# A change to a kernel

A Trainium2 kernel in raw Bass. Each change is traced through the code before it is run; then its result is given, and at the end why.

## The inputs

From the reference program:

~~~python
D_MODEL = 1024
BATCH = 1
SEQ = 1024
DEPTH = 2
N_EVEN = (DEPTH + 1) // 2
N_ODD = DEPTH // 2
MLA_HEADS = 8
MLA_NOPE = 64
MLA_ROPE = 32
MLA_V = 64
MLA_Q_RANK = 256
MLA_KV_RANK = 128
MLA_COLS = MLA_Q_RANK + MLA_KV_RANK + MLA_ROPE
MLA_SCALE = (MLA_NOPE + MLA_ROPE) ** -0.5
Q_BLOCK = 128
GDN_HEADS = 8
GDN_DK = 64
GDN_DV = 64
GDN_CONV = 4
GDN_CHUNK = 64
GDN_QKV = GDN_HEADS * (2 * GDN_DK + GDN_DV)
GDN_COLS = GDN_QKV + 2 * GDN_HEADS + GDN_HEADS * GDN_DV
HY_IN = MLA_COLS + GDN_COLS
HY_MIX = MLA_HEADS * MLA_V + GDN_HEADS * GDN_DV
RET_HEADS = 8
RET_DK = D_MODEL // RET_HEADS
RET_DV = 2 * D_MODEL // RET_HEADS
RET_CHUNK = 128
RET_IN = RET_HEADS * (2 * RET_DK + 2 * RET_DV)
RET_MIX = RET_HEADS * RET_DV
N_GROUPS = 4
EXPERTS_PER_GROUP = 8
N_EXPERTS = N_GROUPS * EXPERTS_PER_GROUP
TOP_K_IN_GROUP = 2
EXPERT_FF = 512
MOE_BLOCK = 128
ROPE_BASE = 10000.0
LN_EPS = 1e-5
RMS_EPS = 1e-6
DEEPNORM_ALPHA = (2.0 * DEPTH) ** 0.25
N_MOD = 6
~~~

The reference program's inputs, by name, type and shape:

~~~text
x: float32 [1, 1024, 1024]
c: float32 [1, 1024]
positions: int32 [1, 1024]
ada_w: float32 [2, 1024, 6144]
ada_b: float32 [2, 6144]
ln_mix_g: float32 [2, 1024]
ln_mix_b: float32 [2, 1024]
ln_ffn_g: float32 [2, 1024]
ln_ffn_b: float32 [2, 1024]
hy_w_in: float32 [1, 1024, 2480]
mla_q_norm: float32 [1, 256]
mla_w_uq: float32 [1, 256, 768]
mla_kv_norm: float32 [1, 128]
mla_w_ukv: float32 [1, 128, 1024]
gdn_conv_w: float32 [1, 4, 1536]
gdn_a_log: float32 [1, 8]
gdn_dt_bias: float32 [1, 8]
gdn_norm: float32 [1, 64]
hy_w_out: float32 [1, 1024, 1024]
ret_w_in: float32 [1, 1024, 6144]
ret_gn_g: float32 [1, 2048]
ret_gn_b: float32 [1, 2048]
ret_w_out: float32 [1, 2048, 1024]
moe_w_group: float32 [2, 1024, 4]
moe_b_group: float32 [2, 4]
moe_w_expert: float32 [2, 1024, 32]
moe_b_expert: float32 [2, 32]
moe_w_gate: float32 [2, 32, 1024, 512]
moe_w_up: float32 [2, 32, 1024, 512]
moe_w_down: float32 [2, 32, 512, 1024]
~~~

## The kernel

This version passes the check below. Parts that the changes do not touch are left out, as marked.

~~~python
import math
from contextlib import ExitStack
import numpy as np
import concourse.bass as bass
from concourse import mybir
from concourse.alu_op_type import AluOpType as ALU
P = 128
D = 1024
T = 1024
NT = T // P
KD = D // P
DEPTH = 2
NMOD = 6
# ... lines 14 to 17 left out
HEADS = 8
QR, KVR, ROPE, NOPE, VD = 256, 128, 32, 64, 64
QD = NOPE + ROPE
MLA_COLS = QR + KVR + ROPE
MLA_SCALE = QD ** -0.5
GD = 64
# ... lines 24 to 27 left out
RDK, RDV = 128, 256
RET_MIX = HEADS * RDV
NG, EPG = 4, 8
NE = NG * EPG
FF = 512
PAIRS = 2 * T
NBLK = PAIRS // P + NE
QUAD = 4
NFREQ = RDK // 2
NVEC = DEPTH * NMOD
FIRST = 2
# ... lines 39 to 43 left out
class Chain:
    def __init__(self, eng, sem, base=0):
        self.eng, self.sem, self.base, self.n = eng, sem, base, 0
# ... lines 47 to 52 left out
class Program:
    def __init__(self, nc, io):
        self.nc, self.io = nc, io
        self.keep = ExitStack()
        self.stages, self.left, self.cleared = 0, [], []
    def sb(self, ctx, name, shape, dt=F32):
        return ctx.enter_context(self.nc.sbuf_tensor(name, shape, dt))
    def ps(self, ctx, name, shape, dt=F32):
        return ctx.enter_context(self.nc.psum_tensor(name, shape, dt))
    def sems(self, ctx, tag, *names):
        while self.cleared and self.cleared[0][0] < self.stages:
            for h in self.cleared.pop(0)[1]:
                self.nc.release_semaphore(h)
# ... lines 66 to 71 stand in the diff
            self.nc.clear_and_free_semaphores(list(self.left))
            self.cleared.append((self.stages, [self.nc.alloc_semaphore(f"cleared_{n}", num=n) for n in nums]))
            self.left.clear()
    def stage(self, ctx):
# ... lines 76 to 79 left out
        return ctx.enter_context(self.nc.Block())
def ada_panel(io, v, kk):
    layer, m = v // NMOD, v % NMOD
    return io["ada_w"][layer, kk * P:(kk + 1) * P, m * D:(m + 1) * D]
def constants(g, x):
    nc, io = g.nc, g.io
    k = g.keep
    g.ident = g.sb(k, "ident", [P, P])
    g.ones = g.sb(k, "ones", [P, P])
    g.upto = g.sb(k, "upto", [P, P])
    g.before = g.sb(k, "before", [P, P])
# ... lines 91 to 94 left out
    g.cols = g.sb(k, "cols", [P, P])
    g.convw = g.sb(k, "convw", [P, CONV, CT])
    g.mod = g.sb(k, "mod", [P, DEPTH, NMOD, KD])
# ... lines 98 to 100 left out
    with ExitStack() as ctx:
        rows = g.sb(ctx, "rows", [P, P])
# ... lines 103 to 107 left out
        turn = g.sb(ctx, "turn", [P, NT, NFREQ])
# ... lines 109 to 117 left out
        w_in = g.sems(ctx, "c", *[f"w_in{i}" for i in range(FIRST * KD)])
        block = g.stage(ctx)
# ... lines 120 to 178 left out
        def _(dve):
# ... lines 180 to 213 left out
            dve.tensor_tensor(mod_flat[:, 0:FIRST * KD], pm[:, 0:FIRST * KD], g.cols[:, 0:FIRST * KD], ALU.add)\
                .then_inc(added, 1)
            dve.wait_ge(added, 1)
            dve.tensor_scalar(g.mod[:, 0, 1, :], g.mod[:, 0, 1, :], 1.0, None, ALU.add).then_inc(added, 1)
        @block.scalar
        def _(act):
            act.wait_ge(colsok, 1)
            act.activation(g.cact[:, :], g.cols[:, NV:NV + KD], ACT.Silu).then_inc(cactok, 1)
            for n, table in enumerate((g.sin, g.cos)):
                act.wait_ge(rope_arg, n + 1)
# ... lines 224 to 282 stand in the diff
    def __init__(self, g, ctx):
        sb = lambda name, shape: g.sb(ctx, "gd_" + name, shape)
        self.qkvT = sb("qkvT", [P, CT, T])
        self.beta = sb("beta", [P, NT, HEADS])
        self.gcol = sb("gcol", [P, NT, HEADS])
        self.ek = sb("ek", [P, NT, HEADS])
        self.egs = sb("egs", [P, NT, HEADS // 2])
        self.rows_dram = g.nc.dram_tensor("gd_rows", [NT * HEADS, P], F32).ap()
        self.inv_dram = [[g.nc.dram_tensor(f"gd_inv{k}{u}", [P, HEADS * 64], F32).ap() for u in range(2)] for k in range(2)]
        self.low_dram = [g.nc.dram_tensor(f"gd_low{u}", [64, 256], F32).ap() for u in range(2)]
def gdn_convolve(g, o, d):
    nc, io = g.nc, g.io
    w_dram = io["hy_w_in"][0].rearrange("(k p) n -> p k n", p=P)
    H = HEADS
    NQK = 2 * H * GD // P
    with ExitStack() as ctx:
# ... lines 299 to 301 left out
        rn = [g.sb(ctx, f"gc_rn{u}", [P, T]) for u in range(2)]
# ... lines 303 to 309 left out
        rows = g.sb(ctx, "gc_rows", [NT * H, P])
# ... lines 311 to 319 left out
        w_in = g.sems(ctx, "gc", "w_in0", "w_in1")
        block = g.stage(ctx)
# ... lines 322 to 385 left out
        def _(dve):
# ... lines 387 to 406 left out
            def conv(m):
# ... lines 408 to 414 left out
                for back in range(1, CONV):
                    ins = dve.scalar_tensor_tensor(out=a[:, back:], in0=x[:, 0:T - back],
# ... lines 417 to 475 left out
def hybrid_inputs(g, o):
    nc, io = g.nc, g.io
    w_dram = io["hy_w_in"][0].rearrange("(k p) n -> p k n", p=P)
# ... lines 479 to 483 left out
    with ExitStack() as ctx:
# ... lines 485 to 508 left out
        block = g.stage(ctx)
# ... lines 510 to 530 left out
        def _(pe):
            def mod_columns(v):
# ... lines 533 to 536 left out
                if v % NMOD in (3, 4):
                    i = v // NMOD * 2 + v % NMOD - 3
                    pe.wait_ge(b_in, 16 * DEPTH)
                    for n in range(KD):
                        at = ffn_at + i * KD + n
# ... lines 542 to 583 left out
            for t in range(NT):
# ... lines 585 to 592 left out
                for c0, c1 in ((0, 480), (480, 768)):
                    at = 0 if c0 == 0 else 512
# ... lines 595 to 690 left out
    nc, io = g.nc, g.io
    NB = T // P
# ... lines 693 to 709 left out
        pt = [g.ps(ctx, f"at_pt{u}", [P, 512]) for u in range(2)]
        po = [g.ps(ctx, f"at_po{u}", [P, 512]) for u in range(2)]
        (w_in, krok, staged, kd, qd, kok, qok, scored, maxed, probs, turned, pTok, pv, topd, invd, normed, oTd, oTok) = g.sems(
            ctx, "at", "w_in", "krok", "staged", "kd", "qd", "kok", "qok", "scored", "maxed", "probs", "turned", "pTok",
            "pv", "topd", "invd", "normed", "oTd", "oTok")
        block = g.stage(ctx)
        PAIR = HEADS // 2
        @block.sync
        def _(sp):
            sp.dma_start(wk_all[:, :, :], io["mla_w_ukv"][0].rearrange("p (h n) -> p h n", h=HEADS)[:, :, 0:NOPE])\
                .then_inc(w_in, 16)
# ... lines 721 to 833 left out
def delta_rule(g, o, d):
    nc = g.nc
    H, C, B = HEADS, P, 16
    W = H * GD
    with ExitStack() as ctx:
        sb = lambda name, shape, dt=F32: g.sb(ctx, "dr_" + name, shape, dt)
# ... lines 840 to 844 left out
        LT, AT = ring("LT", 3, [P, H, C]), ring("AT", 3, [P, H, C])
        kdec, v = ring("kdec", 4, [P, H, GD]), ring("v", 3, [P, H, GD])
        U, X, XT = ring("U", 2, [64, B, B]), ring("X", 2, [64, B, B]), ring("XT", 2, [64, B, B])
# ... lines 848 to 861 left out
        S = dict(zip(names, g.sems(ctx, "dr", *names)))
        grow_in, h_in, low_out, u_in, inv_out, inv_in = (
            g.sems(ctx, "dr", f"{n}0", f"{n}1") for n in ("grow_in", "h_in", "low_out", "u_in", "inv_out", "inv_in"))
        block = g.stage(ctx)
# ... lines 866 to 1206 left out
        def _(dve):
# ... lines 1208 to 1238 left out
            def key_products(b):
# ... lines 1240 to 1245 left out
                for i in range(2):
                    for m in range(H // 2):
                        h = 2 * m + i
                        ins = dve.scalar_tensor_tensor(out=LT[b % 3][:, h, :], in0=bank[4 + i][:, m * C:(m + 1) * C],
# ... lines 1250 to 1252 left out
            def carried(r):
                wait("kvm", r + 1)
                for m in range(H // 2):
                    ins = dve.scalar_tensor_tensor(out=state[:, m, :], in0=state[:, m, :], scalar=d.egs[:, r, m:m + 1],
# ... lines 1257 to 1276 left out
            def differences(c):
                dve.wait_ge(grow_in[c % 2], 16 * (c // 2 + 1))
                for h in range(H):
                    ins = dve.scalar_tensor_tensor(out=dec[c % 2][:, h, :], in0=dec[c % 2][:, h, :],
# ... lines 1281 to 1308 left out
class Hybrid:
    def __init__(self, g, ctx):
        self.mixT = g.sb(ctx, "mixT0", [P, KD, T])
        self.ab = g.sb(ctx, "gdn_ab", [P, NT, 2 * HEADS])
        self.gate = g.sb(ctx, "gdn_gate", [P, NT, HEADS * GD])
    def attention_inputs(self, g, ctx):
        self.latT = g.sb(ctx, "latT", [P, 3, T])
        self.krT = g.sb(ctx, "krT", [ROPE, T])
# ... lines 1317 to 1324 stand in the diff
        sb = lambda name, shape: g.sb(ctx, f"{tag}_{name}", shape)
        self.gate_b = sb("gate_b", [P, D])
        self.gain_b = sb("gain_b", [P, D])
        self.bias_b = sb("bias_b", [P, D])
        self.diag = sb("diag", [P, KD, P])
        self.x = [sb(f"x{i}", [P, D]) for i in range(self.NX)]
        self.z = [sb(f"z{i}", [P, D]) for i in range(self.NZ)]
        self.stats = sb("stats", [P, NT, 2, 6])
        self.mv = sb("mv", [P, NT, 2])
        self.rstd = sb("rstd", [P, NT])
        self.nmr = sb("nmr", [P, NT])
        names = "rows diagd gated gatec zmul zsum stat moments rooted rstdd nmrd normed gained done stored".split()
        self.S = dict(zip(names, g.sems(ctx, tag, *names)))
        self.x_in = g.sems(ctx, tag, *[f"x_in{i}" for i in range(self.NX)])
    def load_rows(self, sp):
        sp.dma_start(self.gain_b[:, :], self.gain_row.partition_broadcast(P)).then_inc(self.S["rows"], 16)
        sp.dma_start(self.bias_b[:, :], self.bias_row.partition_broadcast(P)).then_inc(self.S["rows"], 16)
    def load_x(self, sp, t):
        if t >= self.NX:
            sp.wait_ge(self.S["zsum"], t - self.NX + 1)
        sp.dma_start(self.x[t % self.NX][:, :], self.x_dram[t * P:(t + 1) * P, :])\
            .then_inc(self.x_in[t % self.NX], 16)
    def store(self, sp, t):
        sp.wait_ge(self.S["done"], t + 1)
        sp.dma_start(self.out_dram[t * P:(t + 1) * P, :], self.z[t % self.NZ][:, :]).then_inc(self.S["stored"], 16)
    def traffic(self, sp):
        for t in range(NT + 3):
            if t < NT:
                self.load_x(sp, t)
            if t == 1:
                self.load_rows(sp)
            if t >= 3:
                self.store(sp, t - 3)
        sp.wait_ge(self.S["stored"], 16 * NT)
    def gate_diag(self, dve):
        for kk in range(KD):
            dve.tensor_scalar(self.diag[:, kk, :], self.g.ident[:, :], self.gate[:, kk:kk + 1], None, ALU.mult)\
                .then_inc(self.S["diagd"], 1)
    def gate_rows(self, pe, banks):
        pe.wait_ge(self.S["diagd"], KD)
        for half in range(2):
            mm = pe.matmul(banks[:, half * 512:(half + 1) * 512], self.g.ones[:, :],
                           self.diag[:, 4 * half:4 * half + 4, :], start=True, stop=True)
        mm.then_inc(self.S["gated"], 1)
    def gate_copy(self, act, banks):
# ... lines 1370 to 1389 stand in the diff
        dve.scalar_tensor_tensor(out=z[:, :], in0=self.x[t % self.NX][:, :], scalar=ALPHA, in1=z[:, :], op0=ALU.mult,
                                 op1=ALU.add).then_inc(S["zsum"], 1)
        dve.wait_ge(S["zsum"], t + 1)
        for half in range(2):
            dve.bn_stats(self.stats[:, t, half, :], z[:, half * 512:(half + 1) * 512]).then_inc(S["stat"], 1)
        dve.wait_ge(S["stat"], 2 * t + 2)
        dve.bn_aggr(self.mv[:, t, :], self.stats[:, t, :, :].rearrange("p a b -> p (a b)")).then_inc(S["moments"], 1)
        dve.wait_ge(S["moments"], 2 * t + 1)
        dve.tensor_scalar(self.rstd[:, t:t + 1], self.mv[:, t, 1:2], LN_EPS, None, ALU.add).then_inc(S["moments"], 1)
    def inverse_root(self, dve, t):
        S, r = self.S, self.rstd[:, t:t + 1]
        dve.wait_ge(S["rooted"], t + 1)
        dve.reciprocal(r, r).then_inc(S["rstdd"], 1)
        dve.wait_ge(S["rstdd"], t + 1)
        dve.scalar_tensor_tensor(out=self.nmr[:, t:t + 1], in0=self.mv[:, t, 0:1], scalar=-1.0, in1=r,
                                 op0=ALU.mult, op1=ALU.mult).then_inc(S["nmrd"], 1)
    def apply_gain(self, dve, t):
        S, z = self.S, self.z[t % self.NZ]
        if t == 0:
            dve.wait_ge(S["rows"], 32)
        dve.wait_ge(S["normed"], t + 1)
# ... lines 1411 to 1425 stand in the diff
            pool.wait_ge(S["rows"], 32)
        pool.wait_ge(S["gained"], t + 1)
        pool.tensor_tensor(z[:, :], z[:, :], self.bias_b[:, :], ALU.add).then_inc(S["done"], 1)
# ... lines 1429 to 1435 stand in the diff
        w_in = g.sems(ctx, tag, *[f"w_in{i}" for i in range(nk // 4)])
        block = g.stage(ctx)
        wr = w.rearrange("(k p) n -> p k n", p=P)
        @block.sync
        def _(sp):
            for c in range(nk // 4):
                sp.dma_start(ws[:, 4 * c:4 * c + 4, :], wr[:, 4 * c:4 * c + 4, :]).then_inc(w_in[c], 16)
            rn.traffic(sp)
        @block.tensor
        def _(pe):
            rn.gate_rows(pe, py[2])
            for t in range(NT):
                if t == 2:
                    pe.wait_ge(rn.S["gatec"], 1)
                if t >= 3:
                    pe.wait_ge(rn.S["zmul"], t - 2)
                for kk in range(nk):
                    for half in range(2):
                        if t == 0 and half == 0 and kk % 4 == 0:
                            pe.wait_ge(w_in[kk // 4], 16)
# ... lines 1456 to 1461 stand in the diff
            rn.vector(dve, proj, py)
        @block.scalar
        def _(act):
            rn.gate_copy(act, py[2])
            rn.scalar(act)
        @block.gpsimd
# ... lines 1468 to 1474 stand in the diff
    QK = 2 * RDK
    W = QK + 2 * RDV
# ... lines 1477 to 1483 stand in the diff
        place = sb("place", [P, 1])
        rate = sb("rate", [P, 2, HEADS])
        decay = sb("decay", [P, 2, HEADS])
        chunk_decay = sb("chunk_decay", [P, HEADS])
        qk = [sb(f"qk{i}", [P, 2, RDK]) for i in range(2)]
        tmp = [sb(f"tmp{i}", [P, 2, HK]) for i in range(2)]
        qkr = [sb(f"qkr{i}", [P, 2, RDK]) for i in range(4)]
        v = [sb(f"v{i}", [P, RDV]) for i in range(4)]
        gate = [sb(f"gate{i}", [P, RDV]) for i in range(4)]
# ... lines 1493 to 1495 left out
        z = [sb(f"z{i}", [P, RDV]) for i in range(4)]
        stats = [sb(f"stats{i}", [P, 6]) for i in range(2)]
        mv = [sb(f"mv{i}", [P, 2]) for i in range(2)]
        rstd = [sb(f"rstd{i}", [P, 1]) for i in range(2)]
        p_qkv = [g.ps(ctx, f"ret_pqkv{i}", [P, 512]) for i in range(2)]
        p_gate = [g.ps(ctx, f"ret_pgate{i}", [P, 512]) for i in range(2)]
        p_turn = g.ps(ctx, "ret_pturn", [P, 512])
        p_scores = g.ps(ctx, "ret_pscores", [P, 512])
        p_out = g.ps(ctx, "ret_pout", [P, 512])
        p_back = g.ps(ctx, "ret_pback", [P, 512])
# ... lines 1506 to 1530 stand in the diff
            for h in range(HEADS):
                pool.memset(rate[:, 0, h:h + 1], lg[h]).then_inc(S["placed"], 1)
                pool.memset(rate[:, 1, h:h + 1], -lg[h]).then_inc(S["placed"], 1)
                pool.memset(chunk_decay[:, h:h + 1], math.exp(RDK * lg[h])).then_inc(S["placed"], 1)
            pool.wait_ge(S["rows"], 32)
            for s in range(STEPS):
                h, zb = s // NT, z[s % 4][:, :]
                pool.wait_ge(S["norms"], after(s))
                pool.tensor_tensor(zb, zb, gain[:, h, :], ALU.mult).then_inc(S["gained"], 1)
                pool.wait_ge(S["gained"], 3 * s + 1)
                pool.tensor_tensor(zb, zb, bias[:, h, :], ALU.add).then_inc(S["gained"], 1)
                pool.wait_ge(S["gained"], 3 * s + 2)
                pool.tensor_tensor(zb, zb, gate[s % 4][:, :], ALU.mult).then_inc(S["gained"], 1)
        @block.tensor
        def _(pe):
# ... lines 1546 to 1561 left out
            def turn(s):
# ... lines 1563 to 1601 left out
        def _(act):
# ... lines 1603 to 1609 left out
            def take(s):
                h, b = s // NT, s % 4
                act.wait_ge(S["qkv"], after(s))
                act.wait_ge(S["roped"], max(6 * (s - 1), 0))
                act.wait_ge(S["out"], before(s - 3))
                act.copy(v[b][:, :], p_qkv[s % 2][:, QK:512])
                for i in range(2):
                    ins = act.activation(qk[s % 2][:, i, :], p_qkv[s % 2][:, i * RDK:(i + 1) * RDK], ACT.Copy,
                                         scale=decay[:, i, h:h + 1])
                ins.then_inc(S["taken"], 1)
# ... lines 1620 to 1651 left out
        def _(dve):
# ... lines 1653 to 1659 left out
            def rope(s):
# ... lines 1661 to 1666 left out
                x1, x2 = x[:, :, 0:HK], x[:, :, HK:RDK]
# ... lines 1668 to 1705 left out
class Routing:
    def __init__(self, g, ctx, tag):
        self.weight = g.sb(ctx, f"{tag}_weight", [P, NT, 2])
        self.gate = g.sb(ctx, f"{tag}_gate", [P, D // 2])
        self.dest = g.sb(ctx, f"{tag}_dest", [P, 2, NBLK], I32)
        self.token = g.sb(ctx, f"{tag}_token", [P, NBLK + QUAD], I32)
        self.full = g.sb(ctx, f"{tag}_full", [1, NBLK], I32)
        self.expert = g.sb(ctx, f"{tag}_expert", [1, NBLK], I32)
        self.used = g.sb(ctx, f"{tag}_used", [1, 2], I32)
def route(g, tag, r, layer, ew):
    nc, io = g.nc, g.io
    NR = NG + NE
    BIG = 99.0
    with ExitStack() as ctx:
        sb = lambda name, shape, dt=F32: g.sb(ctx, f"{tag}_{name}", shape, dt)
        w = sb("w", [P, KD, NR])
        bias = sb("bias", [P, NR])
# ... lines 1723 to 1731 left out
        gm, gs, gi, m1, m2, i1, i2, ex, tw = (sb(n, [P, NT]) for n in "gm gs gi m1 m2 i1 i2 ex tw".split())
# ... lines 1733 to 1736 left out
        C = sb("C", [P, NT, NE])
# ... lines 1738 to 1746 left out
        B = [sb(f"B{i}", [P, NBLK]) for i in range(2)]
        NX = NBLK - NE
        be = sb("be", [1, NX, NE])
# ... lines 1750 to 1757 left out
        S = dict(zip(names, g.sems(ctx, tag, *names)))
        block = g.stage(ctx)
        @block.sync
        def _(sp):
            sp.dma_start(bias[:, 0:NG], io["moe_b_group"][layer].partition_broadcast(P)).then_inc(S["b_in"], 16)
            sp.dma_start(bias[:, NG:NR], io["moe_b_expert"][layer].partition_broadcast(P)).then_inc(S["b_in"], 16)
            with nc.allow_non_contiguous_dma(reason="the group logits' weights, 16 bytes a row"):
                sp.dma_start(w[:, :, 0:NG], io["moe_w_group"][layer].rearrange("(k p) n -> p k n", p=P))\
                    .then_inc(S["w_in"], 16)
                sp.dma_start(w[:, :, NG:NR], io["moe_w_expert"][layer].rearrange("(k p) n -> p k n", p=P))\
                    .then_inc(S["w_in"], 16)
            ew.first_loads(sp)
        @block.gpsimd
        def _(pool):
            pool.iota(iota_i[:, :], [[1, P]], base=0, channel_multiplier=0).then_inc(S["iotas"], 1)
            pool.iota(tok_i[:, :], [[P, NT]], base=1, channel_multiplier=1).then_inc(S["iotas"], 1)
            pool.tensor_tensor(diag[:, :, :], bc(g.ident[:, :].unsqueeze(1), [P, KD, P]),
                               bc(g.mod[:, layer, 5, :].unsqueeze(2), [P, KD, P]), ALU.mult).then_inc(S["diagd"], 1)
# ... lines 1776 to 1804 left out
        def _(act):
            act.wait_ge(S["grp"], 1)
            act.activation(t4[:, :, :], t4[:, :, :], ACT.Exp).then_inc(S["gexp"], 1)
            act.wait_ge(S["diff"], 1)
            act.activation(ex[:, :], ex[:, :], ACT.Exp).then_inc(S["dexp"], 1)
            act.wait_ge(S["gated"], 1)
            act.copy(r.gate[:, :], pgate[:, :]).then_inc(S["gatec"], 1)
# ... lines 1812 to 1924 left out
class ExpertWeights:
    AHEAD = 3
    def __init__(self, g, ctx, tag, layer):
        io = g.io
        self.g, self.ctx, self.tag = g, ctx, tag
        self.gu = [g.sb(ctx, f"{tag}_gu{u}", [P, 2, KD, FF]) for u in range(self.AHEAD)]
        self.d = [g.sb(ctx, f"{tag}_d{u}", [P, FF // P, D]) for u in range(2)]
        self.gu_in = g.sems(ctx, tag, *[f"gu_in{u}" for u in range(QUAD)])
        self.d_in = g.sems(ctx, tag, "d_in0", "d_in1")
        self.gate_w = io["moe_w_gate"][layer].rearrange("e (p k) f -> e p k f", p=P)
        self.up_w = io["moe_w_up"][layer].rearrange("e (p k) f -> e p k f", p=P)
        self.down_w = io["moe_w_down"][layer].rearrange("e (h p j) n -> e h p j n", p=P, j=2)
# ... lines 1937 to 1946 left out
    def first_loads(self, sp):
        self.load_gu(sp, 0, 0)
        self.load_gu(sp, 1, 1)
        self.load_d(sp, 0, 0)
        self.load_gu(sp, 2, 2)
def experts(g, tag, r, ew, x_dram, y_dram, layer):
    nc, io = g.nc, g.io
# ... lines 1954 to 1957 left out
    shift, scale = g.ffn_mod[:, layer, 0, :], g.ffn_mod[:, layer, 1, :]
    ew.last_slot()
    with ExitStack() as ctx:
        sb = lambda name, shape, dt=F32: g.sb(ctx, f"{tag}_{name}", shape, dt)
# ... lines 1962 to 1974 left out
        S = dict(zip(names, g.sems(ctx, tag, *names)))
        pairs = {n: g.sems(ctx, tag, n + "0", n + "1") for n in "idxd didxd x_in stored".split()}
        block = g.stage(ctx)
# ... lines 1978 to 2055 left out
        def _(pe):
            def turn(m, u):
# ... lines 2058 to 2100 left out
            def gates(m, u, second):
# ... lines 2102 to 2139 left out
        def _(act):
            def take(m, u):
                reach(act, S["xt_a"], m * QUAD + (u + 1))
                reach(act, S["gu_a"], m * QUAD + (u - 1))
                reach(act, S["gu_b"], m * QUAD + (u - 1))
                for j in range(4):
                    ins = act.activation(xT[u % 2][:, j, :], px[0][:, j * P:(j + 1) * P], ACT.Identity,
                                         bias=shift[:, j:j + 1], scale=scale[:, j:j + 1])
                ins.then_inc(S["xa"], 1)
# ... lines 2149 to 2168 left out
        def _(dve):
            def take(m, u):
                reach(dve, S["xt_b"], m * QUAD + (u + 1))
                reach(dve, S["gu_a"], m * QUAD + (u - 1))
                reach(dve, S["gu_b"], m * QUAD + (u - 1))
                for j in range(4):
                    ins = dve.tensor_scalar(xT[u % 2][:, 4 + j, :], px[1][:, j * P:(j + 1) * P], scale[:, 4 + j:5 + j],
                                            shift[:, 4 + j:5 + j], ALU.mult, ALU.add)
                ins.then_inc(S["xd"], 1)
# ... lines 2178 to 2202 left out
            with dve.Fori(1, quads_used(dve)) as m:
                for u in range(QUAD):
                    back = (m, u - 1) if u else (m - 1, QUAD - 1)
                    hid_copy(*back)
                    take(*((m, u + 1) if u < QUAD - 1 else (m + 1, 0)))
                    hidden(m, u)
                    half_copy(*back)
# ... lines 2210 to 2216 stand in the diff
        sb = lambda name, shape: g.sb(ctx, f"{tag}_{name}", shape)
        gain_b, bias_b = sb("gain_b", [P, D]), sb("bias_b", [P, D])
        x = [sb(f"x{b}", [P, D]) for b in range(NR)]
        rows = [[sb(f"r{k}_{b}", [P, D]) for b in range(NR)] for k in range(2)]
        z = [sb(f"z{b}", [P, D]) for b in range(NR)]
        weights = sb("weights", [P, NT, 2, P])
        alpha = sb("alpha", [P, P])
# ... lines 2224 to 2229 stand in the diff
        stored = g.sems(ctx, tag, *[f"stored{b}" for b in range(NR)])
        block = g.stage(ctx)
        @block.sync
        def _(sp):
            for t in range(NT):
                if t >= NR:
                    sp.wait_ge(S["summed"], t - NR + 1)
                for k in range(2):
                    sp.dma_start(rows[k][t % NR][:, :], y_dram[k * T + t * P:k * T + (t + 1) * P, :])\
                        .then_inc(r_in[t % NR], 16)
                sp.dma_start(x[t % NR][:, :], x_dram[t * P:(t + 1) * P, :]).then_inc(r_in[t % NR], 16)
# ... lines 2241 to 2246 stand in the diff
            for t in range(NT):
                pe.wait_ge(r_in[t % NR], 48 * (t // NR + 1))
                if t >= NB:
                    pe.wait_ge(S["normed"], t - NB + 1)
                for half in range(2):
                    cols = slice(half * 512, (half + 1) * 512)
                    for k in range(2):
# ... lines 2254 to 2259 stand in the diff
            for t in range(NT):
# ... lines 2261 to 2267 stand in the diff
                    for half in range(2):
                        dve.bn_stats(stats[:, t, half, :], py[t % NB][:, half * 512:(half + 1) * 512]).then_inc(S["stat"], 1)
                    dve.wait_ge(S["stat"], 2 * t + 2)
                    dve.bn_aggr(mv[:, t, :], stats[:, t, :, :].rearrange("p a b -> p (a b)")).then_inc(S["moments"], 1)
                    dve.wait_ge(S["moments"], 2 * t + 1)
                    dve.tensor_scalar(rstd[:, t:t + 1], mv[:, t, 1:2], LN_EPS, None, ALU.add).then_inc(S["moments"], 1)
                if 0 <= n - 1 < NT:
                    t = n - 1
                    root = rstd[:, t:t + 1]
                    dve.wait_ge(S["rooted"], t + 1)
                    dve.reciprocal(root, root).then_inc(S["rstdd"], 1)
                    dve.wait_ge(S["rstdd"], t + 1)
                    dve.scalar_tensor_tensor(out=nmr[:, t:t + 1], in0=mv[:, t, 0:1], scalar=-1.0, in1=root,
                                             op0=ALU.mult, op1=ALU.mult).then_inc(S["nmrd"], 1)
                if 0 <= n - 2 < NT:
                    t = n - 2
                    if t == 0:
# ... lines 2285 to 2303 stand in the diff
            for t in range(NT):
                pool.wait_ge(S["gained"], t + 1)
                pool.tensor_tensor(z[t % NR][:, :], z[t % NR][:, :], bias_b[:, :], ALU.add).then_inc(S["done"], 1)
                pool.wait_ge(S["done"], t + 1)
# ... lines 2308 to 2349 stand in the diff
                o.attention_inputs(g, ctx)
                hybrid_inputs(g, o)
                attention(g, o)
# ... lines 2353 to 2365 stand in the diff
        "mla_q_norm", "mla_w_uq", "mla_kv_norm", "mla_w_ukv", "gdn_conv_w", "gdn_a_log", "gdn_dt_bias", "gdn_norm",
        "hy_w_out", "ret_w_in", "ret_gn_g", "ret_gn_b", "ret_w_out", "moe_w_group", "moe_b_group", "moe_w_expert",
        "moe_b_expert", "moe_w_gate", "moe_w_up", "moe_w_down"]
def kernel(**inputs):
# ... lines 2370 to 2374 left out
    arrays, io = {}, {}
    for name in _INS:
        a = _np.ascontiguousarray(inputs[name])
        arrays[f"in_{name}_dram"] = a
        io[name] = nc.dram_tensor(f"in_{name}_dram", a.shape, _mybir.dt.from_np(a.dtype), kind="ExternalInput").ap()
# ... lines 2380 to 2383 left out
~~~

## The check

Each version is built for the chip and then run in the instruction-level simulator with its race detector on. The run must end, and the outputs must be finite and agree with the reference within bounds. A version can fail by a data race, a semaphore race, a deadlock, NaN or inf, wrong values, a read of memory that it has not written, or a refusal by the build. The simulator fills memory that was never written with NaN and refuses most reads of bytes that still belong to an earlier tile.

## Change 1, to the kernel above

~~~diff
--- before.py
+++ after.py
@@ -66,6 +66,8 @@
         got = [self.nc.alloc_semaphore(f"{tag}_{n}") for n in names]
         ctx.callback(self.left.extend, got)
         return got
+    def columns(self, t):
+        return self.hT[:, :, t * P:(t + 1) * P]
     def clear_left(self):
         nums = [h.num for h in self.left]
         if nums:
@@ -224,59 +226,50 @@
                 act.activation(table[:, :, :], table[:, :, :], ACT.Sin).then_inc(ropes, 1)
     g.qnorm = g.cols[:, NV + KD:NV + KD + 2]
     g.kvnorm = g.cols[:, NV + KD + 2:NV + KD + 3]
-def modulate(g, tag, x_dram, layer, which):
+class Turn:
+    def __init__(self, g, ctx, tag, layer, which):
+        self.g = g
+        self.pt = [g.ps(ctx, f"{tag}_pt{i}", [P, 512]) for i in range(2)]
+        self.turned, self.act_out, self.dve_out = g.sems(ctx, tag, "turned", "act_out", "dve_out")
+        self.shift, self.scale = g.mod[:, layer, 3 * which, :], g.mod[:, layer, 3 * which + 1, :]
+    def tensor(self, pe, t, z):
+        for half, out in enumerate((self.act_out, self.dve_out)):
+            if t:
+                pe.wait_ge(out, t)
+            for j in range(4):
+                kk = 4 * half + j
+                mm = pe.transpose(self.pt[half][:, j * P:(j + 1) * P], z[:, kk * P:(kk + 1) * P], self.g.ident[:, :])
+            mm.then_inc(self.turned, 1)
+    def scalar(self, act, t, out):
+        act.wait_ge(self.turned, 2 * t + 1)
+        for kk in range(4):
+            ins = act.activation(out[:, kk, :], self.pt[0][:, kk * P:(kk + 1) * P], ACT.Identity,
+                                 bias=self.shift[:, kk:kk + 1], scale=self.scale[:, kk:kk + 1])
+        ins.then_inc(self.act_out, 1)
+    def vector(self, dve, t, out):
+        dve.wait_ge(self.turned, 2 * t + 2)
+        for kk in range(4, 8):
+            ins = dve.tensor_scalar(out[:, kk, :], self.pt[1][:, (kk - 4) * P:(kk - 3) * P],
+                                    self.scale[:, kk:kk + 1], self.shift[:, kk:kk + 1], ALU.mult, ALU.add)
+        ins.then_inc(self.dve_out, 1)
+def modulate(g, tag, layer, which):
     nc = g.nc
-    loaded = x_dram is None
-    NB = NT if loaded else 4
     with ExitStack() as ctx:
-        xin = g.xin if loaded else g.sb(ctx, f"{tag}_xin", [P, NB, D])
-        pt = [g.ps(ctx, f"{tag}_pt{i}", [P, 512]) for i in range(4)]
-        turned, *outs = g.sems(ctx, tag, "turned", "act_out", "dve_out")
-        x_in = g.sems(ctx, tag, *[f"x_in{i}" for i in range(4)])
+        tiles = [Turn(g, ctx, f"{tag}{i}", layer, which) for i in range(2)]
         block = g.stage(ctx)
-        shift, scale = g.mod[:, layer, 3 * which, :], g.mod[:, layer, 3 * which + 1, :]
-        @block.sync
-        def _(sp):
-            for t in range(0 if loaded else NT):
-                if t >= 4:
-                    sp.wait_ge(turned, 2 * (t - 4) + 2)
-                sp.dma_start(xin[:, t % 4, :], x_dram[t * P:(t + 1) * P, :]).then_inc(x_in[t % 4], 16)
         @block.tensor
         def _(pe):
+            pe.wait_ge(g.x_in, 16 * NT)
             for t in range(NT):
-                if loaded:
-                    pe.wait_ge(g.x_in, 16 * NT)
-                else:
-                    pe.wait_ge(x_in[t % 4], 16 * (t // 4 + 1))
-                for half in range(2):
-                    n = 2 * t + half
-                    if n >= 4:
-                        pe.wait_ge(outs[half], t - 1)
-                    for j in range(4):
-                        kk = 4 * half + j
-                        mm = pe.transpose(pt[n % 4][:, j * P:(j + 1) * P], xin[:, t % NB, kk * P:(kk + 1) * P],
-                                          g.ident[:, :])
-                    mm.then_inc(turned, 1)
-        def take(eng, half, out):
-            for t in range(NT):
-                n = 2 * t + half
-                eng.wait_ge(turned, n + 1)
-                for j in range(4):
-                    kk = 4 * half + j
-                    dst, src = g.hT[:, kk, t * P:(t + 1) * P], pt[n % 4][:, j * P:(j + 1) * P]
-                    if half == 0:
-                        ins = eng.activation(dst, src, ACT.Identity, bias=shift[:, kk:kk + 1],
-                                             scale=scale[:, kk:kk + 1])
-                    else:
-                        ins = eng.tensor_scalar(dst, src, scale[:, kk:kk + 1], shift[:, kk:kk + 1],
-                                                ALU.mult, ALU.add)
-                ins.then_inc(out, 1)
+                tiles[t % 2].tensor(pe, t // 2, g.xin[:, t, :])
         @block.scalar
         def _(act):
-            take(nc.scalar, 0, outs[0])
+            for t in range(NT):
+                tiles[t % 2].scalar(act, t // 2, g.columns(t))
         @block.vector
         def _(dve):
-            take(nc.vector, 1, outs[1])
+            for t in range(NT):
+                tiles[t % 2].vector(dve, t // 2, g.columns(t))
 def bc(ap, shape):
     return ap.to_broadcast(list(shape))
 class GatedDelta:
@@ -1317,8 +1310,8 @@
         self.v = g.sb(ctx, "mla_v", [P, NT, HEADS * VD])
         self.q = g.sb(ctx, "mla_q", [P, NT, HEADS, QD])
 class ResidualNorm:
-    NZ, NX = 5, 4
-    def __init__(self, g, ctx, tag, x_dram, out_dram, layer, gate, gain, bias):
+    def __init__(self, g, ctx, tag, x_dram, out_dram, layer, gate, gain, bias, NX, NZ, turn):
+        self.NX, self.NZ, self.turn = NX, NZ, turn
         self.g, self.x_dram, self.out_dram = g, x_dram, out_dram
         self.gain_row, self.bias_row = gain, bias
         self.gate = g.mod[:, layer, gate, :]
@@ -1370,20 +1363,21 @@
         act.wait_ge(self.S["gated"], 1)
         act.copy(self.gate_b[:, :], banks[:, :]).then_inc(self.S["gatec"], 1)
     def vector(self, dve, ready, y):
-        for t in range(NT + 2):
-            if t < NT:
-                dve.wait_ge(ready, t + 1)
-                self.sum_and_moments(dve, t, y[t % len(y)][:, :])
-            if 0 <= t - 1 < NT:
-                self.inverse_root(dve, t - 1)
-            if 0 <= t - 2 < NT:
-                self.apply_gain(dve, t - 2)
+        for t in range(NT):
+            dve.wait_ge(ready, t + 1)
+            self.sum_and_moments(dve, t, y[t % len(y)][:, :])
+            self.inverse_root(dve, t)
+            self.apply_gain(dve, t)
+            if t:
+                self.turn.vector(dve, t - 1, self.g.columns(t - 1))
+        self.turn.vector(dve, NT - 1, self.g.columns(NT - 1))
     def sum_and_moments(self, dve, t, y):
         S, z = self.S, self.z[t % self.NZ]
         if t == 0:
             dve.wait_ge(S["gatec"], 1)
         if t >= self.NZ:
             dve.wait_ge(S["stored"], 16 * (t - self.NZ + 1))
+            dve.wait_ge(self.turn.turned, 2 * (t - self.NZ + 1))
         dve.tensor_tensor(z[:, :], y, self.gate_b[:, :], ALU.mult).then_inc(S["zmul"], 1)
         dve.wait_ge(S["zmul"], t + 1)
         dve.wait_ge(self.x_in[t % self.NX], 16 * (t // self.NX + 1))
@@ -1411,15 +1405,19 @@
         dve.tensor_tensor(z[:, :], z[:, :], self.gain_b[:, :], ALU.mult).then_inc(S["gained"], 1)
     def scalar(self, act):
         S = self.S
-        for t in range(NT + 1):
-            if t < NT:
-                act.wait_ge(S["moments"], 2 * t + 2)
-                act.activation(self.rstd[:, t:t + 1], self.rstd[:, t:t + 1], ACT.Sqrt).then_inc(S["rooted"], 1)
-            if t >= 1:
-                p, z = t - 1, self.z[(t - 1) % self.NZ]
-                act.wait_ge(S["nmrd"], p + 1)
-                act.activation(z[:, :], z[:, :], ACT.Identity, bias=self.nmr[:, p:p + 1],
-                               scale=self.rstd[:, p:p + 1]).then_inc(S["normed"], 1)
+        for t in range(NT):
+            z = self.z[t % self.NZ]
+            act.wait_ge(S["moments"], 2 * t + 2)
+            act.activation(self.rstd[:, t:t + 1], self.rstd[:, t:t + 1], ACT.Sqrt).then_inc(S["rooted"], 1)
+            act.wait_ge(S["nmrd"], t + 1)
+            act.activation(z[:, :], z[:, :], ACT.Identity, bias=self.nmr[:, t:t + 1],
+                           scale=self.rstd[:, t:t + 1]).then_inc(S["normed"], 1)
+            if t:
+                self.turn.scalar(act, t - 1, self.g.columns(t - 1))
+        self.turn.scalar(act, NT - 1, self.g.columns(NT - 1))
+    def tensor(self, pe, t):
+        pe.wait_ge(self.S["done"], t + 1)
+        self.turn.tensor(pe, t, self.z[t % self.NZ])
     def pool(self, pool, t):
         S, z = self.S, self.z[t % self.NZ]
         if t == 0:
@@ -1429,7 +1427,9 @@
 def mix_out(g, tag, mixT, nk, w, x_dram, out_dram, layer):
     nc, io = g.nc, g.io
     with ExitStack() as ctx:
-        rn = ResidualNorm(g, ctx, tag, x_dram, out_dram, layer, 2, io["ln_mix_g"][layer], io["ln_mix_b"][layer])
+        turn = Turn(g, ctx, f"{tag}t", layer, 1)
+        rn = ResidualNorm(g, ctx, tag, x_dram, out_dram, layer, 2, io["ln_mix_g"][layer], io["ln_mix_b"][layer],
+                          NX=16 // nk + 1, NZ=16 // nk + 2, turn=turn)
         ws = g.sb(ctx, f"{tag}_w", [P, nk, D])
         py = [g.ps(ctx, f"{tag}_py{i}", [P, D]) for i in range(3)]
         proj, = g.sems(ctx, tag, "proj")
@@ -1456,6 +1456,9 @@
                         mm = pe.matmul(py[t % 3][:, half * 512:(half + 1) * 512], mixT[:, kk, t * P:(t + 1) * P],
                                        ws[:, kk, half * 512:(half + 1) * 512], start=(kk == 0), stop=(kk == nk - 1))
                 mm.then_inc(proj, 1)
+                if t:
+                    rn.tensor(pe, t - 1)
+            rn.tensor(pe, NT - 1)
         @block.vector
         def _(dve):
             rn.gate_diag(dve)
@@ -1468,7 +1471,26 @@
         def _(pool):
             for t in range(NT):
                 rn.pool(pool, t)
-def retention(g, mixT):
+class RetentionWeights:
+    def __init__(self, g, ctx):
+        self.w = [ctx.enter_context(g.nc.sbuf_tensor(f"ret_w{u}", [P, KD, 2 * RDK + 2 * RDV], F32, side="right"))
+                  for u in range(2)]
+        self.w_in = g.sems(ctx, "ret", "w_in0", "w_in1")
+        w_dram = g.io["ret_w_in"][0].rearrange("(k p) n -> p k n", p=P)
+        self.parts = []
+        at = off = 0
+        for width in (RDK, RDK, RDV, RDV):
+            cols = w_dram[:, :, at:at + HEADS * width].rearrange("p k (h n) -> p k h n", n=width)
+            self.parts.append((off, width, cols))
+            at += HEADS * width
+            off += width
+    def load(self, sp, h):
+        for off, width, cols in self.parts:
+            sp.dma_start(self.w[h % 2][:, :, off:off + width], cols[:, :, h, :]).then_inc(self.w_in[h % 2], 16)
+    def first_loads(self, sp):
+        self.load(sp, 0)
+        self.load(sp, 1)
+def retention(g, mixT, rw):
     nc, io = g.nc, g.io
     STEPS = HEADS * NT
     HK = RDK // 2
@@ -1477,7 +1499,7 @@
     lg = [math.log(1.0 - 2.0 ** (-5.0 - h)) for h in range(HEADS)]
     with ExitStack() as ctx:
         sb = lambda name, shape, dt=F32: g.sb(ctx, f"ret_{name}", shape, dt)
-        w = [sb(f"w{u}", [P, KD, W]) for u in range(2)]
+        w, w_in = rw.w, rw.w_in
         gain = sb("gain", [P, HEADS, RDV])
         bias = sb("bias", [P, HEADS, RDV])
         place_i = sb("place_i", [P, 1], I32)
@@ -1506,25 +1528,14 @@
         names = ("rows placed rates exps qkv gates taken gated roped turned turnc scored masked out moments logs roots norms "
                  "gained back backc").split()
         S = dict(zip(names, g.sems(ctx, "ret", *names)))
-        w_in = g.sems(ctx, "ret", "w_in0", "w_in1")
         block = g.stage(ctx)
-        w_dram = io["ret_w_in"][0].rearrange("(k p) n -> p k n", p=P)
-        parts = []
-        at = off = 0
-        for width in (RDK, RDK, RDV, RDV):
-            cols = w_dram[:, :, at:at + HEADS * width].rearrange("p k (h n) -> p k h n", n=width)
-            parts.append((off, width, cols))
-            at += HEADS * width
-            off += width
         before = lambda s: max(s, 0)
         after = lambda s: s + 1
         @block.sync
         def _(sp):
-            for h in range(HEADS):
-                if h >= 2:
-                    sp.wait_ge(S["gates"], (h - 1) * NT)
-                for off, width, cols in parts:
-                    sp.dma_start(w[h % 2][:, :, off:off + width], cols[:, :, h, :]).then_inc(w_in[h % 2], 16)
+            for h in range(2, HEADS):
+                sp.wait_ge(S["gates"], (h - 1) * NT)
+                rw.load(sp, h)
         @block.gpsimd
         def _(pool):
             pool.iota(place_i[:, :], [[1, 1]], base=1, channel_multiplier=1).then_inc(S["placed"], 1)
@@ -2210,7 +2221,7 @@
             end = quad_last(dve)
             hid_copy(end, QUAD - 1)
             half_copy(end, QUAD - 1)
-def combine(g, tag, r, y_dram, x_dram, out_dram, layer):
+def combine(g, tag, r, y_dram, x_dram, out_dram, layer, ahead=None):
     nc, io = g.nc, g.io
     NR, NB = 4, 3
     with ExitStack() as ctx:
@@ -2224,6 +2235,7 @@
         stats = sb("stats", [P, NT, 2, 6])
         mv, rstd, nmr = sb("mv", [P, NT, 2]), sb("rstd", [P, NT]), sb("nmr", [P, NT])
         py = [g.ps(ctx, f"{tag}_py{i}", [P, D]) for i in range(NB)]
+        turn = Turn(g, ctx, f"{tag}t", layer + 1, 0) if ahead else None
         names = "vec_in weighed summed stat moments rooted rstdd nmrd normed gained done".split()
         S = dict(zip(names, g.sems(ctx, tag, *names)))
         r_in = g.sems(ctx, tag, *[f"r_in{b}" for b in range(NR)])
@@ -2241,6 +2253,8 @@
                 if t == 1:
                     sp.dma_start(gain_b[:, :], io["ln_ffn_g"][layer].partition_broadcast(P)).then_inc(S["vec_in"], 16)
                     sp.dma_start(bias_b[:, :], io["ln_ffn_b"][layer].partition_broadcast(P)).then_inc(S["vec_in"], 16)
+            if ahead:
+                ahead.first_loads(sp)
         @block.tensor
         def _(pe):
             pe.wait_ge(S["weighed"], 2 * NT + 1)
@@ -2254,6 +2268,13 @@
                         pe.matmul(py[t % NB][:, cols], weights[:, t, k, :], rows[k][t % NR][:, cols], start=(k == 0), stop=False)
                     mm = pe.matmul(py[t % NB][:, cols], alpha[:, :], x[t % NR][:, cols], start=False, stop=True)
                 mm.then_inc(S["summed"], 1)
+                if turn and t >= 3:
+                    pe.wait_ge(S["done"], t - 2)
+                    turn.tensor(pe, t - 3, z[(t - 3) % NR])
+            if turn:
+                for t in range(NT - 3, NT):
+                    pe.wait_ge(S["done"], t + 1)
+                    turn.tensor(pe, t, z[t % NR])
         @block.vector
         def _(dve):
             dve.tensor_scalar(alpha[:, :], g.ident[:, :], ALPHA, None, ALU.mult).then_inc(S["weighed"], 1)
@@ -2261,7 +2282,7 @@
                 for k in range(2):
                     dve.tensor_scalar(weights[:, t, k, :], g.ident[:, :], r.weight[:, t, k:k + 1], None, ALU.mult)\
                         .then_inc(S["weighed"], 1)
-            for n in range(NT + 2):
+            for n in range(NT + 3):
                 if n < NT:
                     t = n
                     dve.wait_ge(S["summed"], t + 1)
@@ -2285,19 +2306,25 @@
                         dve.wait_ge(S["vec_in"], 32)
                     dve.wait_ge(S["normed"], t + 1)
                     dve.tensor_tensor(z[t % NR][:, :], z[t % NR][:, :], gain_b[:, :], ALU.mult).then_inc(S["gained"], 1)
+                if turn and n >= 3:
+                    turn.vector(dve, n - 3, g.columns(n - 3))
         @block.scalar
         def _(act):
-            for n in range(NT + 1):
+            for n in range(NT + 3):
                 if n < NT:
                     act.wait_ge(S["moments"], 2 * n + 2)
                     act.activation(rstd[:, n:n + 1], rstd[:, n:n + 1], ACT.Sqrt).then_inc(S["rooted"], 1)
-                if n >= 1:
+                if 1 <= n <= NT:
                     t = n - 1
                     act.wait_ge(S["nmrd"], t + 1)
                     if t >= NR:
                         act.wait_ge(stored[t % NR], 16 * (t // NR))
+                        if turn:
+                            act.wait_ge(turn.turned, 2 * (t - NR + 1))
                     act.activation(z[t % NR][:, :], py[t % NB][:, :], ACT.Identity, bias=nmr[:, t:t + 1],
                                    scale=rstd[:, t:t + 1]).then_inc(S["normed"], 1)
+                if turn and n >= 3:
+                    turn.scalar(act, n - 3, g.columns(n - 3))
         @block.gpsimd
         def _(pool):
             pool.wait_ge(S["vec_in"], 32)
@@ -2308,42 +2335,36 @@
                 pool.dma_start(out_dram[t * P:(t + 1) * P, :], z[t % NR][:, :]).then_inc(stored[t % NR], 16)
             for b in range(NR):
                 pool.wait_ge(stored[b], 16 * (NT // NR))
-def moe(g, tag, x_dram, out_dram, layer):
+def moe(g, tag, x_dram, out_dram, layer, turned, following=None):
     with ExitStack() as ctx:
         r = Routing(g, ctx, tag)
         with ExitStack() as ectx:
             ew = ExpertWeights(g, ectx, f"{tag}w", layer)
-            with ExitStack() as hctx:
-                modulated(g, hctx, f"{tag}h")
-                modulate(g, f"{tag}m", x_dram, layer, 1)
-                route(g, f"{tag}r", r, layer, ew)
+            route(g, f"{tag}r", r, layer, ew)
+            turned.close()
             experts(g, f"{tag}e", r, ew, x_dram, g.y_dram, layer)
-        combine(g, f"{tag}c", r, g.y_dram, x_dram, out_dram, layer)
-def modulated(g, ctx, tag):
+        ahead = following() if following else None
+        combine(g, f"{tag}c", r, g.y_dram, x_dram, out_dram, layer, ahead)
+    return ahead
+def turned_rows(g, ctx, tag):
     g.hT = ctx.enter_context(g.nc.sbuf_tensor(f"hT_{tag}", [P, KD, T], F32, side="right"))
-def layer_1(g, x2, out):
-    nc, io = g.nc, g.io
-    x3 = nc.dram_tensor("x3", [T, D], F32).ap()
-    with ExitStack() as mixer:
-        mixT = g.sb(mixer, "mixT1", [P, RET_MIX // P, T])
-        with ExitStack() as hctx:
-            modulated(g, hctx, "mix1")
-            modulate(g, "m1", x2, 1, 0)
-            retention(g, mixT)
-        mix_out(g, "mo1", mixT, RET_MIX // P, io["ret_w_out"][0], x2, x3, 1)
-    moe(g, "f1", x3, out.rearrange("b s d -> (b s) d"), 1)
 def build(nc, io, out):
     g = Program(nc, io)
     x = io["x"].rearrange("b s d -> (b s) d")
+    x1, x2, x3 = (nc.dram_tensor(n, [T, D], F32).ap() for n in ("x1", "x2", "x3"))
     g.y_dram = nc.dram_tensor("expert_rows", [PAIRS, D], F32).ap()
+    mix0, ffn0, mix1, ffn1 = (ExitStack() for _ in range(4))
+    def retention_ahead():
+        turned_rows(g, mix1, "mix1")
+        return RetentionWeights(g, mix1)
     with g.keep:
-        hctx, xctx = ExitStack(), ExitStack()
-        modulated(g, hctx, "mix0")
+        xctx = ExitStack()
+        turned_rows(g, mix0, "mix0")
         g.xin = xctx.enter_context(nc.sbuf_tensor("m0_xin", [P, NT, D], F32, side="right"))
         g.x_in, = g.sems(xctx, "m0", "x_all")
         constants(g, x)
         with ExitStack() as mixer:
-            modulate(g, "m0", None, 0, 0)
+            modulate(g, "m0", 0, 0)
             xctx.close()
             o = Hybrid(g, mixer)
             with ExitStack() as ctx:
@@ -2353,13 +2374,18 @@
             with ExitStack() as ctx:
                 d = GatedDelta(g, ctx)
                 gdn_convolve(g, o, d)
-                hctx.close()
+                mix0.close()
                 delta_rule(g, o, d)
-            x1 = nc.dram_tensor("x1", [T, D], F32).ap()
+            turned_rows(g, ffn0, "ffn0")
             mix_out(g, "mo0", o.mixT, KD, io["hy_w_out"][0], x, x1, 0)
-        x2 = nc.dram_tensor("x2", [T, D], F32).ap()
-        moe(g, "f0", x1, x2, 0)
-        layer_1(g, x2, out)
+        ahead = moe(g, "f0", x1, x2, 0, ffn0, retention_ahead)
+        with ExitStack() as mixer:
+            mixT = g.sb(mixer, "mixT1", [P, RET_MIX // P, T])
+            retention(g, mixT, ahead)
+            mix1.close()
+            turned_rows(g, ffn1, "ffn1")
+            mix_out(g, "mo1", mixT, RET_MIX // P, io["ret_w_out"][0], x2, x3, 1)
+        moe(g, "f1", x3, out.rearrange("b s d -> (b s) d"), 1, ffn1)
     g.clear_left()
     nc.all_engine_barrier()
 _INS = ["x", "c", "positions", "ada_w", "ada_b", "ln_mix_g", "ln_mix_b", "ln_ffn_g", "ln_ffn_b", "hy_w_in",
~~~

### Trace

1. Hunks in order.
- `columns` added: slices `g.hT`.
- `Turn` replaces the body of `modulate`: 2 PSUM banks and `turned`, `act_out`, `dve_out` each. `modulate` uses two Turns and `g.xin`.
- `ResidualNorm` takes NX, NZ and `turn`.
- `vector` and `scalar` lose their software skew and gain turn calls; `sum_and_moments` gains a wait on `turned`; `tensor` is new.
- `mix_out` makes a Turn, with NX=3, NZ=4 (nk=8) or NX=2, NZ=3 (nk=16); PE calls `rn.tensor`.
- `RetentionWeights`: two right-side buffers, `w_in` semaphores, early loads; `retention` loads only h>=2.
- `combine`: optional Turn and `ahead`; loops run to NT+3.
- `moe`/`build`: lifetimes of hT moved to `ffn0`, `mix1`, `ffn1`.

2. Turn's handshake. PE for local t: `pe.wait_ge(out, t)` per half, four transposes, `turned` +1. After t=0 `turned` is 2; ACT waited for 1, DVE for 2. At t=1 half 0 waits for `act_out` 1, half 1 for `dve_out` 1, so neither bank is rewritten before it has been read. ACT reads only `pt[0]` and DVE only `pt[1]`. The Trainium skill's PSUM page makes a collision a matter of bank and quadrant; these are different banks, and PE is held off each until its reader has finished. PE completes matmuls in order, so the counts of `turned` name their halves.

3. `modulate` m0. Tile 7 is `tiles[1]`, local 3: ACT waits for 7, DVE for 8, and PE reaches 8. `pe.wait_ge(g.x_in, 16 * NT)` now precedes the loop once, still before any transpose. 4 banks. Scale and shift are the same `g.mod` slices, 3*which and 3*which+1.

4. PSUM elsewhere. `mix_out`: py is 3 tensors of 4 KiB, 6 banks, plus 2 for Turn: 8. `combine`: NB=3, 6 plus 2: 8. Both fill PSUM exactly. `retention` has no Turn.

5. Does `mix_out` deadlock, now that the skew is gone?
- PE t=0: matmuls, `proj` 1. DVE t=0: zmul, zsum, moments 2; ACT sqrt, `rooted` 1; DVE reciprocal, `nmrd` 1; ACT normalizes, `normed` 1; DVE `gained` 1; pool `done` 1.
- PE t=1: `proj` 2, then waits for `done` 1, transposes tile 0, `turned` 2. DVE t=1 finishes gain 1 and then waits for `turned` 2; ACT likewise for 1.
- PE t=4: `zmul` 2, `proj` 5, then `done` 4 (DVE's t=3 gain, before its `turn.vector(2)`), `act_out` 3 and `dve_out` 3. DVE's `turn.vector(2)` needs `turned` 6, given by PE at t=3. No cycle.
- Last: PE after the loop waits for `done` 8; DVE and ACT make their final turn of tile 7 at `turned` 16 and 15.

6. z slots with NZ=3. Tile 3 rewrites z[0] after `stored` 16 and `turned` 2, that is, tile 0 stored and both halves transposed; PE transposes tile 0 at t=1. Tile 7 waits for `stored` 80 and `turned` 10, tile 4. Every other writer of z follows zmul by zsum, nmrd, normed and gained.

7. SP traffic with NX=2, NZ=3. Iteration 2 waits for `zsum` 1. Iteration 5's load waits for `zsum` 4, tile 3, which needs store 0, issued at iteration 3. Iteration 7's load waits for `zsum` 6, tile 5, needing store 2, issued at iteration 5. Always two iterations back. Slot x[0] is refilled only after zsum of tile 0.

8. Is `stored` a semaphore race? Several stores share it, and the Trainium skill's DMA page warns that a later DMA's early increments can fill the count. The wait `16 * (t - NZ + 1)` keeps its form, and stores were already issued on `done` alone with NZ=5, where store 1 could be in flight at tile 5's wait. The smaller ring only moves the same pattern earlier; the added `turned` wait does not weaken it. What the check says about this pattern should not change, though it remains a small doubt.

9. `combine` with turn. PE t=3: `summed` 4, then `done` 1. DVE n=2 gained tile 0 after `summed` 3 and `normed` 1, so `done` 1 comes. DVE n=3 finishes gain 1, then `turn.vector(0)` on `turned` 2. ACT n=5 writes tile 4 into z[0] after `stored[0]` 16 and `turned` 2. PE t=6 waits for `normed` 4 (ACT n=4) and `done` 4 (DVE n=5), and transposes tile 3; ACT n=8 needs `turned` 8, exactly that. PE's tail transposes 5, 6, 7 at `done` 6, 7, 8; DVE n=8 waits for `turned` 12 after gain 6, while tile 5 was gained at n=7. n=10 turns tile 7. The bounds `0 <= n - 1 < NT` and `1 <= n <= NT` keep the extra trips empty, also when turn is None.

10. Data and names. z after `done` is the row written to x1, x2 or x3, so transposing it equals the former load. `Turn(g, ctx, f"{tag}t", layer + 1, 0)` uses g.mod[:, 1, 0/1], as m1 did. `following()` sets `g.hT` to mix1 before `combine` takes columns; `route` reads ffn0's or ffn1's before `turned.close()`. `experts` turns its own rows. New tags m00, m01, mo0t, f0ct are distinct among the printed names.

11. Retention weights. First loads go to both slots, 4 DMAs each on `w_in[0]` and `w_in[1]`; retention issues h=2 after `gates` 8, so 64 per head per slot is unchanged. The semaphores live in `mix1`, so they join `left` only after retention. The PE's waits are left out, but their counts need not change. The slots' memory is first written in combine, a block after experts.

12. Right-side order. hT_mix0 then xin; xin closes first. hT_mix1 then w0, w1; the stack closes in reverse, before hT_ffn1. ffn0 opens after `mix0.close()`.

13. Space in mo1, bytes per partition: mixT 65536, hT 32768, ws 65536, three rows 12288, diag 4096, x 8192, z 12288, small 512: 201216. Against about 212992 usable, 11776 remain for constants. Printed ones: four matrices 2048, cols 512, convw 768 at most, mod 384; sin and cos, if shaped as `turn`, 4096: about 7.8 KB. Convw in fact is 4·12·4 = 192, so about 7.2 KB, leaving some 4.5 KB for the unprinted few. Lines 91 to 94 are left out, so this closes only as likely. Combine f0: 80 KiB right, about 81 left, 3 routing, which fits easily.

14. Weighing. No unordered pair, cycle or stale byte appears. The riskiest new access is the reuse of z while PE transposes it, closed by `dve.wait_ge(self.turn.turned, 2 * (t - self.NZ + 1))` and its twin in `combine`. The remaining doubt is the space in mo1. The forecast is a pass.

Verdict before the run: it passes the check (chance of passing: 84 in 100).

### Result

The version failed with a semaphore race.

~~~text
SemaphoreRace: DVE (I-7259) waits for semaphore $133 mo0_stored >= 16, which can be met by SP (I-6907) (incremented it to 16) and also by SP (I-6919) (incremented it to 64): on hardware the wait may pass after either.
~~~

## Trying a fix

SP I-6907, reaching 16, is store 0 of mo0; I-6919, reaching 64, is store 3. With NZ=4, DVE at tile 4 waits for `mo0_stored` >= 16 before rewriting z[0]. Store 3 needs only `done` 4. Without the skew, gain 3 precedes that DVE wait, so store 3 may be in flight there. No wait on store 0 precedes it either, so it is ordered after neither, and increments of several stores can add up to 16. Before, gain 3 followed tile 5's wait, although stores 1 and 2 were already loose. Step 8 saw the pattern but dismissed it. Each wait must count its own slot's stores: one semaphore per z slot, as `combine` has, covers mo0 and mo1 and keeps the order. The final SP wait must then count each slot.

~~~diff
--- before.py
+++ after.py
@@ -1327,7 +1327,8 @@
         self.rstd = sb("rstd", [P, NT])
         self.nmr = sb("nmr", [P, NT])
-        names = "rows diagd gated gatec zmul zsum stat moments rooted rstdd nmrd normed gained done stored".split()
+        names = "rows diagd gated gatec zmul zsum stat moments rooted rstdd nmrd normed gained done".split()
         self.S = dict(zip(names, g.sems(ctx, tag, *names)))
         self.x_in = g.sems(ctx, tag, *[f"x_in{i}" for i in range(self.NX)])
+        self.stored = g.sems(ctx, tag, *[f"stored{i}" for i in range(self.NZ)])
     def load_rows(self, sp):
         sp.dma_start(self.gain_b[:, :], self.gain_row.partition_broadcast(P)).then_inc(self.S["rows"], 16)
@@ -1340,5 +1341,6 @@
     def store(self, sp, t):
         sp.wait_ge(self.S["done"], t + 1)
-        sp.dma_start(self.out_dram[t * P:(t + 1) * P, :], self.z[t % self.NZ][:, :]).then_inc(self.S["stored"], 16)
+        sp.dma_start(self.out_dram[t * P:(t + 1) * P, :], self.z[t % self.NZ][:, :])\
+            .then_inc(self.stored[t % self.NZ], 16)
     def traffic(self, sp):
         for t in range(NT + 3):
@@ -1349,5 +1351,6 @@
             if t >= 3:
                 self.store(sp, t - 3)
-        sp.wait_ge(self.S["stored"], 16 * NT)
+        for b in range(self.NZ):
+            sp.wait_ge(self.stored[b], 16 * len(range(b, NT, self.NZ)))
     def gate_diag(self, dve):
         for kk in range(KD):
@@ -1377,5 +1380,5 @@
             dve.wait_ge(S["gatec"], 1)
         if t >= self.NZ:
-            dve.wait_ge(S["stored"], 16 * (t - self.NZ + 1))
+            dve.wait_ge(self.stored[t % self.NZ], 16 * (t // self.NZ))
             dve.wait_ge(self.turn.turned, 2 * (t - self.NZ + 1))
         dve.tensor_tensor(z[:, :], y, self.gate_b[:, :], ALU.mult).then_inc(S["zmul"], 1)
~~~

Tile t now waits for 16 * (t // NZ) on its slot, exactly the earlier stores there; store t follows through `done`, after the wait. The final counts are 2 per slot for NZ=4, and 3, 3, 2 for NZ=3. No SBUF is added; mo0 gains three semaphores and mo1 two, a small number. The order of loads and stores stays, so no cycle arises. The main risk is a second fault later, most likely the space in mo1. Chance of passing: 85 in 100.

The patched version passed the check.

The run reports no race, deadlock or space refusal; the patched version was not run on a chip. The patch cures the fault: each count now names one slot's stores. Its cost is three more semaphores in mo0 and two in mo1.

## Why change 1 failed

The rule that decides the case is on the Trainium skill's DMA page: DMAs in flight on one semaphore can fill a count with partial completions; one semaphore per in-flight slot is the page's advice. An uncounted increment is safe when ordered after the wait or after the increments that it counted.

Before the change, the skewed `vector` put tile 5's wait ahead of the gains of tiles 3 and 4. That kept store 3 after the wait. It did not protect against stores 1 and 2; why the check accepted those is not printed.

By that page a chip could be harmed: `zmul` may overwrite z[0] while store 0 still reads it (not run).

The trace in hindsight. The forecast was wrong at step 8. It found the shared semaphore and cited the right warning, then leaned on "The smaller ring only moves the same pattern earlier", which rests on the passing code doing the same. The stores able to precede the wait were never counted.

The printed loops give that count. In the old `vector`, `sum_and_moments` of tile 5 follows `apply_gain` of tile 2, so stores 0, 1 and 2 could have been issued; step 8 named only store 1 beside store 0. In the new one every store of mo0's four-slot ring can be out. Step 6 likewise read `stored` 16 as "tile 0 stored", which the page denies while later stores on the same semaphore can be in flight. The `turned` wait orders the transposes, not the stores.

Step 14's "No unordered pair, cycle or stale byte appears" is false too: the rewrite of z[0] is not ordered after store 0. Its riskiest access was the right buffer with the wrong reader: the store, not the PE. Step 13 left mo1's space as likely; the patched version keeps those buffers and passes.

To carry over. Where DMAs share one semaphore, and above all when a change removes a loop's skew or shrinks a ring, list the DMAs that can be issued before each wait on it. If one that the wait does not count can be in flight together with one that it counts, the count does not say which has landed.
